# A change to a kernel

A Trainium2 kernel in raw Bass. Each change is traced through the code before it is run; then its result is given, and at the end why.

## The inputs

From the reference program:

~~~python
D_MODEL = 1024
BATCH = 1
SEQ = 1024
DEPTH = 2
N_MIXERS = 2
EPS = 1e-6
ATTN_HEADS = 16
ATTN_KV_HEADS = 4
ATTN_HEAD_DIM = D_MODEL // ATTN_HEADS
ATTN_GROUP = ATTN_HEADS // ATTN_KV_HEADS
WINDOW = 128
BLOCK = 128
ROPE_THETA = 500000.0
ROPE_DIM = ATTN_HEAD_DIM // 4
Q_W = ATTN_HEADS * ATTN_HEAD_DIM
KV_W = ATTN_KV_HEADS * ATTN_HEAD_DIM
MEM_LEN = 256
MEM_HEADS = 4
MEM_HEAD_DIM = 128
MEM_W = MEM_HEADS * MEM_HEAD_DIM
LRU_WIDTH = D_MODEL
LRU_BLOCKS = 8
LRU_BLOCK_DIM = LRU_WIDTH // LRU_BLOCKS
LRU_C = 8.0
CONV_WIDTH = 4
CONV_LEFT = (CONV_WIDTH - 1) // 2
ATTN_IN_W = Q_W + 2 * KV_W + MEM_W
LRU_IN_W = 2 * LRU_WIDTH + MEM_W
MIX_OUT_W = Q_W + MEM_W
D_FF = 4 * D_MODEL
NEG = -1e30
DEPTH_2 = 1
CHUNK = 64
GLA_HEADS = 4
GLA_DK = D_MODEL // 2
GLA_DV = D_MODEL
GLA_HEAD_DK = GLA_DK // GLA_HEADS
GLA_HEAD_DV = GLA_DV // GLA_HEADS
GATE_RANK = 16
GATE_TAU = 16.0
POOL_WIDTH = D_MODEL
POOL_WINDOWS = (2, 4, 8, 16)
POOL_GROUPS = len(POOL_WINDOWS)
N_BRANCHES = 2
def setup_inputs(seed=0):
    out = dict(first_inputs(seed))
    for name, value in second_inputs(seed + 1).items():
        if name != "x":
            out[name + "_2"] = value
    return out
def setup_inputs(seed=0):
    import zlib
    import numpy as np
    out = dict(_drawn_inputs(seed))
    spreads = {}
    factors = {'mem_norm': 4.922, 'attn_sinks': 8.0, 'lru_ba': 28.822, 'lru_bx': 6.35}
    for name, (base, spread) in spreads.items():
        noise = np.random.default_rng([zlib.crc32(name.encode()), seed]).standard_normal(out[name].shape)
        drawn = base * np.exp(spread * noise) if base else spread * noise
        out[name] = __import__('jax').numpy.asarray(drawn.astype(out[name].dtype))
    for name, factor in factors.items():
        out[name] = (out[name] * factor).astype(out[name].dtype)
    return out
~~~

## The kernel

This version passes the check below. Parts that the changes do not touch are left out, as marked.

~~~python
from contextlib import ExitStack, contextmanager
import numpy as np
import concourse.bass as bass
from concourse import mybir
F32 = mybir.dt.float32
F32R = mybir.dt.float32r
I32 = mybir.dt.int32
ALU = mybir.AluOpType
ACT = mybir.ActivationFunctionType
AX_X = mybir.AxisListType.X
P = 128
D = 1024
S = 1024
KT = D // P
NBLK = S // P
MEM = 256
MEM_HEADS = 4
HEADS = 16
EARLY = 6
# ... lines 20 to 22 left out
MEM_SCALE = 128 ** -0.5
# ... lines 24 to 35 left out
WINDOWS = (2, 4, 8, 16)
# ... lines 37 to 43 stand in the diff
PHASES += [("gla", 4 * HEAD_JOBS, "act"), ("pool", 8, "act"), ("gate_b", 8, "act"),
           ("proj_a", 8, "dve"), ("proj_b", 8, "dve"), ("out", 8, "dve")]
START, BASE, PREV = {}, {}, {}
_n, _done, _before = 0, {"act": 0, "dve": 0}, None
for _name, _count, _eng in PHASES:
    START[_name], BASE[_name], PREV[_name] = _n, dict(_done), _before
# ... lines 50 to 52 left out
N_JOBS = _n
# ... lines 54 to 60 stand in the diff
    return KT * sum(n not in LATE for n in NORMS[1:NORMS.index(name)])
VCOLS, _at = {}, 0
for _name, _n in (("mix_norm", 16), ("mlp_norm", 16), ("mem_norm", 8), ("final_norm", 8), ("sinks", 16),
# ... lines 64 to 75 left out
        self.eng, self.sem, self.turn, self.per, self.n = eng, sem, None, 0, 0
    def link(self, ins):
        ins.then_inc(self.sem, 1)
        self.n += 1
        self.eng.wait_ge(self.sem, self.n if self.turn is None else self.turn * self.per + self.n)
# ... lines 81 to 88 left out
def build(nc, xT, memT, pos, wjobs, lru_w, alpha_w, alpha_up, pool_w, vec, const, masks, pair_masks, inv_count,
          ln_rows, scratch, gate_tiles, kv_tiles, out):
    with ExitStack() as ctx:
        base = (nc.sbuf_base + 31) // 32 * 32
        def sb(name, shape, dt, at):
            return nc.alloc_sbuf_tensor_at(name, shape, dt, offset=base + at)
        def sem(name):
            return ctx.enter_context(nc.semaphore(name))
        KB = 1024
        X_AT, H_AT, U_AT, W_AT, R_AT = 0, 32 * KB, 96 * KB, 160 * KB, 184 * KB
        X = sb("X", [P, KT, S], F32, X_AT)
        Hhi = sb("Hhi", [P, KT, S], F32R, H_AT)
        Hlo = sb("Hlo", [P, KT, S], F32R, H_AT + 32 * KB)
# ... lines 102 to 106 left out
        T = sb("T", [P, 2, S], F32, R_AT)
        MK = sb("MK", [P, MEM_HEADS, MEM], F32, R_AT + 8 * KB)
        MV = sb("MV", [P, 2, MEM_HEADS, P], F32, R_AT + 12 * KB)
# ... lines 110 to 112 left out
        O_sb = sb("O_sb", [P, 2, P], F32, R_AT + 19 * KB + 832)
        probsT = sb("probsT", [P, 2, 3 * P], F32, R_AT + 20 * KB + 832)
        squares = sb("squares", [P, 2, S], F32, H_AT + 48 * KB)
        acc = sb("acc", [P, S], F32, H_AT + 56 * KB)
# ... lines 117 to 122 stand in the diff
        MK1 = sb("MK1", [P, MEM_HEADS, MEM], F32, U_AT + 12 * KB)
        MV1 = sb("MV1", [P, 2, MEM_HEADS, P], F32, U_AT + 16 * KB)
        mixed = sb("mixed", [P, KT, S], F32, U_AT + 32 * KB)
# ... lines 126 to 133 left out
        probs = sb("probs", [P, 2, 3 * P], F32, X_AT + 29 * KB)
# ... lines 135 to 146 stand in the diff
        dec = sb("dec", [P, S], F32, U_AT + 24 * KB)
# ... lines 148 to 174 left out
        both = sb("both", [P, KT, S], F32, H_AT)
# ... lines 176 to 187 left out
        G = ctx.enter_context(nc.psum_tensor("G", [P, 2, S], F32))
# ... lines 189 to 193 left out
        def vcol(name, i):
            return vecs[:, VCOLS[name] + i:VCOLS[name] + i + 1]
# ... lines 196 to 200 left out
        job_done = sem("job_done")
        evac = {"act": sem("evac_act"), "dve": sem("evac_dve")}
# ... lines 203 to 206 left out
        x_saved = sem("x_saved")
        mem_in, mem_ready = sem("mem_in"), sem("mem_ready")
        kv_saved, kv_in = sem("kv_saved"), sem("kv_in")
        pos_in, masks_in, pads = sem("pos_in"), sem("masks_in"), sem("pads")
        out_done = sem("out_done")
        norm_s = {k: sem(f"norm_{k}") for k in ("sq", "acc", "ssq", "var", "r", "t", "hi", "lo")}
        def attn_sems(name):
            return {k: sem(f"{name}_{k}") for k in ("sc", "mx", "pr", "pt", "pc", "pv", "os", "ot", "oc")}
        attns = {n: attn_sems(n) for n in ("am", "aw")}
# ... lines 216 to 220 left out
        early_hi, early_lo = sem("early_hi"), sem("early_lo")
        lw_in = [sem("lw_in0"), sem("lw_in1")]
        l_dec, l_xc, l_mm, l_sig, l_exp, l_a2, l_e, l_sq, l_ix, l_h, l_sum, l_y = (
            sem("l_" + k) for k in ("dec", "xc", "mm", "sig", "exp", "a2", "e", "sq", "ix", "h", "sum", "y"))
        l_dx, l_de = sem("l_dx"), sem("l_de")
        g_in, g_low, g_lowc, g_z, g_abs, g_min, g_zero = (sem("g_" + k) for k in ("in", "low", "lowc", "z", "abs", "min", "zero"))
        g_diff, g_exp, g_dq, g_dk, g_w, g_keep = (sem("g_" + k) for k in ("diff", "exp", "dq", "dk", "w", "keep"))
        g_vt, g_vc, g_kt, g_kc, g_up, g_st, g_o, g_oc = (sem("g_" + k) for k in ("vt", "vc", "kt", "kc", "up", "st", "o", "oc"))
        g_s0 = sem("g_s0")
        g_cd, g_sq, g_ss, g_ssq, g_r, g_y = (sem("g_" + k) for k in ("cd", "sq", "ss", "ssq", "r", "y"))
# ... lines 231 to 236 stand in the diff
        o_tr, o_xt, o_ev, o_st, o_ag, o_sd, o_rs, o_ce, o_y = (
            sem("o_" + k) for k in ("tr", "xt", "ev", "st", "ag", "sd", "rs", "ce", "y"))
        ln_in, out_to = sem("ln_in"), [out_done, sem("out_done1")]
        def sums(width):
            return AUX[:, 0, 0:width] if width <= 512 else AUX[:, 0:2, :].rearrange("p a n -> p (a n)")
        def tile_of(t, m):
            return t[:, bass.ds(m, 1), :].rearrange("p a n -> p (a n)")
# ... lines 244 to 246 left out
        def wait_apart(eng, semaphore, value):
            eng.wait_ge(semaphore, value)
            eng.sem_inc(stood[eng], 1)
# ... lines 250 to 349 left out
        def _(pe):
# ... lines 351 to 356 left out
            def job_part(q, n, par, hi, lo, ready, kt=KT, width=S):
# ... lines 358 to 362 left out
                if c == 0 and ready is not None:
                    pe.wait_ge(*(ready(k) if callable(ready) else (ready[0], ready[1] + (k + 1))))
# ... lines 365 to 368 left out
                if q == kt * halves - 1:
                    mm.then_inc(job_done, 1)
# ... lines 371 to 379 stand in the diff
                    for par in range(2):
                        psum_waits(name, i * 2 + par, par)
                        job(i * 2 + (START[name] + par), par, hi, lo, ready, **kw)
                        if after:
                            after(i, par)
            def sum_squares(name, width):
# ... lines 386 to 392 stand in the diff
            def mem_phase(l):
                name = f"mem{l}"
                for half in range(2):
                    with pe.Fori(0, 2) as i:
                        for par in range(2):
# ... lines 398 to 403 left out
                            mm.then_inc(job_done, 1)
                            if half:
# ... lines 406 to 408 left out
                                for t in range(2):
# ... lines 410 to 416 stand in the diff
                    b, h = u // subs, u % subs
# ... lines 418 to 453 left out
                if (U - 2) % subs == subs - 1:
                    turn_result((U - 2) // subs)
                weigh(U - 1)
# ... lines 457 to 463 stand in the diff
                psum_waits(name, 0, 0)
                job(START[name], 0, Hhi, Hlo, (norm_s["lo"], tiles_before(f"nmix{l}")))
# ... lines 466 to 486 stand in the diff
                else:
# ... lines 488 to 497 left out
            def window():
                shift = 1 + BASE["k"]["act"] - START["k"]
                for par in range(2):
                    after = START["k"] + par + 1
                    def between():
# ... lines 503 to 526 left out
                def tile(g, par, last=False):
                    p = g * 2 + par
                    after = p + (START["q"] + 1)
# ... lines 530 to 533 left out
                    def between(u):
# ... lines 535 to 545 left out
            def project_out(l):
                name = f"wo_mixed{l}"
                def ready(k):
                    return (early_lo, EARLY * l + k + 1) if k < EARLY else (split_lo[l], k - EARLY + 1)
                if l:
                    for q in range(12, 16):
                        job_part(q, START[name], 0, Hhi, Hlo, ready)
                    psum_waits(name, 1, 1)
                    job(START[name] + 1, 1, Hhi, Hlo, ready)
                    with pe.Fori(1, 4) as i:
                        for par in range(2):
                            psum_waits(name, i * 2 + par, par)
                            job(i * 2 + (START[name] + par), par, Hhi, Hlo, ready)
# ... lines 559 to 561 left out
            def mlp(l):
# ... lines 563 to 567 left out
                        job(c * 16 + i * 2 + (n0 + par), par, Hhi, Hlo, (norm_s["lo"], tiles_before(f"nmlp{l}")))
                def down(c):
# ... lines 570 to 578 left out
                down(0)
                with pe.Fori(1, 4) as c:
                    with pe.Fori(0, 4) as i:
# ... lines 582 to 588 stand in the diff
                            mm = pe.matmul(AUX[:, 2 * g + c, :], lw[:, par, 2 * dr + g, :], xc[par][:, c * 512:(c + 1) * 512],
                                           start=True, stop=True)
# ... lines 591 to 609 stand in the diff
                block_of(6, 3, 0)
                block_of(7, 3, 1, ahead=False)
            def gla():
# ... lines 613 to 624 left out
                shift = 1 + a0 - START["gla"]
# ... lines 626 to 650 left out
                def head(h, last=False):
# ... lines 652 to 773 left out
            sum_squares("nmix0", S)
            mem_phase(1)
            mem_attention(0)
# ... lines 777 to 783 stand in the diff
            mlp(1)
            sum_squares("nfin", S)
# ... lines 786 to 792 left out
        def _(act):
# ... lines 794 to 800 left out
            def square(name, k, src, width=S):
                if k >= 2:
                    act.wait_ge(norm_s["acc"], KT * NORMS.index(name) + k - 1)
                act.activation(squares[:, k % 2, 0:width], src[:, k, :], ACT.Square).then_inc(norm_s["sq"], 1)
            def root(name, width=S):
                act.wait_ge(norm_s["ssq"], NORMS.index(name) + 1)
                act.activation(rstd[:, 0:width], sums(width), ACT.Sqrt, bias=eps_col, scale=1.0 / D).then_inc(norm_s["r"], 1)
# ... lines 808 to 819 stand in the diff
                    act.dma_start(pmask[:], pair_masks).then_inc(g_in, 16)
                root(name)
                for k in range(KT):
                    high(name, k)
            def empty(n, par, dst, width=S):
# ... lines 825 to 830 stand in the diff
                root("nmem", MEM)
                for m in range(4):
                    empty(START["mem0"] + m, m % 2, MK[:, m, :], MEM)
# ... lines 834 to 839 left out
                for k in range(KT):
                    empty(START["mem1"] + k, k % 2, MK1[:, k, :] if k < 4 else MT[:, k % 2, :], MEM)
                    high("nmix0", k)
                act.wait_ge(mvc, 8)
# ... lines 844 to 850 stand in the diff
                        act.wait_ge(s["pt"], i * U + (u - 1))
                    if u >= 4:
                        act.wait_ge(s["os"], i * NBLK + ((u - 4) // subs + 1))
                    wait_apart(act, s["mx"], i * U + (u + 1))
                    t = u % 4
                    negm = stat[:, 4 + t:5 + t]
                    if sink:
                        act.activation(stat[:, 12 + t:13 + t], sink(u % subs), ACT.Exp, bias=negm)
                        src = probs[:, u % 2, :]
                    else:
                        src = scored(par, u, nk * P)
                    act.activation(probs[:, u % 2, 0:nk * P], src, ACT.Exp, bias=negm, scale=scale,
                                   accum_out=stat[:, 8 + t:9 + t]).then_inc(s["pr"], 1)
                def copies(u):
                    act.wait_ge(s["pt"], i * U + (u + 1))
                    if u >= 2:
                        act.wait_ge(s["pv"], i * U + (u - 1))
                    act.copy(probsT[:, u % 2, 0:nk * P], AUX[:, 2, 0:nk * P]).then_inc(s["pc"], 1)
                def result(b):
                    wait_apart(act, s["ot"], i * NBLK + (b + 1))
                    act.copy(dst(b), G[:, par, 512:512 + P]).then_inc(s["oc"], 1)
                exp(0)
                for u in range(U):
                    if u + 1 < U:
                        exp(u + 1)
                    copies(u)
                    if u >= 2 and (u - 1) % subs == 0:
                        result((u - 2) // subs)
                if (U - 2) % subs == subs - 1:
                    result((U - 2) // subs)
                result(NBLK - 1)
            def mem_attention(l):
                name = f"mq{l}"
                if l:
                    act.wait_ge(l_y, 2 + 7)
# ... lines 886 to 895 stand in the diff
                    act.wait_ge(trig, n + 1)
# ... lines 897 to 908 left out
                with act.Fori(0, KV) as g:
                    for par in range(2):
                        empty(g * 2 + (START["q"] + par), par, T[:, 0, :])
                        attention(attns["aw"], g * 2 + par, par, 2, 3,
                                  lambda b: mixed[:, bass.ds(g * 2 + par, 1), b * P:(b + 1) * P].rearrange("p a n -> p (a n)"),
                                  SINK_SCALE, lambda h: dcol("sinks", g * 4 + (2 * par + h)))
            def project_out(l):
# ... lines 916 to 924 stand in the diff
                    act.copy(MOhi[:, k, :], mo[:, k, :]).then_inc(split_hi[l], 1)
                act.wait_ge(split_lo[l], KT - EARLY + MEM_HEADS)
                act.dma_start(X[:], xT if l == 0 else scratch[0]).then_inc(x_back[l], 16)
            def mlp(l):
                name = f"nmlp{l}"
                r = NORMS.index(name)
                for k in range(KT):
                    act.wait_ge(evac["dve"], 3 + BASE[f"wo_mem{l}"]["dve"] + k)
# ... lines 933 to 948 left out
                act.wait_ge(norm_s["ssq"], r + 1)
                act.activation(r2[:], sums(S), ACT.Sqrt, bias=eps_col, scale=1.0 / D).then_inc(norm_s["r"], 1)
# ... lines 951 to 954 left out
                        up(c, i)
# ... lines 956 to 968 stand in the diff
                    act.wait_ge(w_split, n)
                    act.wait_ge(w_loaded[par], i * 16 + 16)
                    wait_apart(act, job_done, n - 1)
                    act.copy(whi[:, par], wraw[:, par]).then_inc(w_hi, 1)
                def sigmoids(j, par, dr):
                    if dr == 0:
                        act.wait_ge(l_y, j + 1)
                    wait_apart(act, l_mm, j * 2 + (dr + 1))
                    for g, (dst, b) in enumerate(((rg[par], "lru_ba"), (ig[par], "lru_bx"))):
                        act.activation(dst[:, dr], AUX[:, 2 * g:2 * g + 2, :].rearrange("p a n -> p (a n)"),
                                       ACT.Sigmoid, bias=dcol(b, j + 8 * dr)).then_inc(l_sig, 1)
                def decays(j, par):
# ... lines 981 to 988 stand in the diff
                        act.activation(r, r, ACT.Tanh, scale=c).then_inc(l_exp, 1)
                def roots(j):
                    for dr in range(2):
# ... lines 992 to 999 stand in the diff
                        decays(jm1, 1 - par)
# ... lines 1001 to 1006 left out
                    if j1 is not None:
# ... lines 1008 to 1014 stand in the diff
                    block_of(i * 2 + 1, 1, i * 2, i * 2 + 2, True)
# ... lines 1016 to 1022 left out
            def gla():
# ... lines 1024 to 1046 left out
                def head(h, last=False):
                    n0 = h * HEAD_JOBS + START["gla"]
                    head = gsum[:, bass.ds(h, 1), :].rearrange("p a n -> p (a n)")
# ... lines 1050 to 1165 left out
            def layer_norm():
# ... lines 1167 to 1173 left out
                for t in range(NBLK):
# ... lines 1175 to 1177 left out
                    act.activation(ln_sd[:, t:t + 1], ln_mv[:, t, 1:2], ACT.Sqrt, bias=stat[:, 31:32]).then_inc(o_sd, 1)
# ... lines 1179 to 1181 left out
            act.wait_ge(norm_s["lo"], tiles_before("nmix0") + KT)
            act.dma_start(sin[:].bitcast(I32), pos).then_inc(pos_in, 16)
            act.dma_start(wmask[:], masks).then_inc(masks_in, 16)
            mem_attention(0)
# ... lines 1186 to 1193 stand in the diff
            project_out(1)
            mlp(1)
            norm("nfin", "down13")
            act.wait_ge(norm_s["lo"], tiles_before("nfin") + KT)
            act.dma_start(scratch[0], X[:]).then_inc(x2_saved, 16)
# ... lines 1199 to 1206 left out
        def _(dve):
# ... lines 1208 to 1216 left out
                    dve.tensor_copy(acc[:, 0:width], squares[:, 0, 0:width]).then_inc(norm_s["acc"], 1)
# ... lines 1218 to 1244 left out
                    dve.tensor_tensor(Hlo[:, k, :], T[:, k % 2, :], Hhi[:, k, :], ALU.subtract).then_inc(s["lo"], 1)
            def norm(name, gain, inplace=False):
                invert(name)
                split_norm(name, gain, inplace)
            def start():
# ... lines 1250 to 1255 left out
                def values(dst, m, turn):
                    dve.wait_ge(mvt, turn + 1)
                    dve.tensor_copy(dst[:, :, m, :], AUX[:, 2, 0:MEM].rearrange("p (t n) -> p t n", t=2)).then_inc(mvc, 1)
                for k in range(KT):
                    add_square("nmix0", k)
                for m in range(4):
# ... lines 1262 to 1268 stand in the diff
                    t = u % 4
                    mx, negm = stat[:, t:t + 1], stat[:, 4 + t:5 + t]
                    if sink and u >= 2:
                        dve.wait_ge(s["pt"], i * U + (u - 1))
                    wait_apart(dve, s["sc"], i * U + (u + 1))
                    if sink:
                        m = {0: 0, NBLK - 1: 2}.get(u // subs, 1)
                        chain.link(dve.tensor_tensor_reduce(probs[:, u % 2, :], scored(par, u, nk * P), wmask[:, m, :],
                                                            1.0, -3e38, ALU.add, ALU.max, mx))
                        dve.tensor_scalar(negm, mx, -scale, stat[:, 20 + u % subs:21 + u % subs], ALU.mult, ALU.min)\
                           .then_inc(s["mx"], 1)
                    else:
                        chain.link(dve.reduce_max(mx, scored(par, u, nk * P), AX_X))
                        dve.tensor_scalar(negm, mx, -scale, None, ALU.mult).then_inc(s["mx"], 1)
                def scale_out(b):
                    dve.wait_ge(s["pr"], i * U + (b + 1) * subs)
                    t = b * subs % 4
                    total = stat[:, 8 + t:8 + t + subs]
                    if sink:
                        chain.link(dve.tensor_tensor(total, total, stat[:, 12 + t:12 + t + subs], ALU.add))
                    inv = stat[:, 16 + t:16 + t + subs]
                    chain.link(dve.reciprocal(inv, total))
                    dve.wait_ge(s["pv"], i * U + (b + 1) * subs)
                    if b >= 2:
                        dve.wait_ge(s["ot"], i * NBLK + (b - 1))
                    dve.tensor_tensor(O_sb[:, b % 2, :].rearrange("p (h d) -> p h d", h=subs),
                                      AUX[:, 3, 0:P].rearrange("p (h d) -> p h d", h=subs),
                                      inv.rearrange("p (h a) -> p h a", a=1).broadcast_to([P, subs, dim]), ALU.mult)\
                       .then_inc(s["os"], 1)
                if sink:
                    for h in range(subs):
                        chain.link(dve.tensor_scalar(stat[:, 20 + h:21 + h], sink(h), -1.0, None, ALU.mult))
                peak(0)
                peak(1)
                for u in range(U):
                    if u and u % subs == 0:
                        scale_out(u // subs - 1)
                    if u + 2 < U:
                        peak(u + 2)
                scale_out(NBLK - 1)
# ... lines 1309 to 1315 stand in the diff
                c1 = 6.28125
# ... lines 1317 to 1358 left out
            def add_last_to_x(phase, name):
# ... lines 1360 to 1371 stand in the diff
                    dve.wait_ge(norm_s["hi"], tiles_before(name) + k + 1)
                    dve.scalar_tensor_tensor(Hlo[:, k, :], X[:, k, :], gain(k), Hhi[:, k, :], ALU.mult, ALU.subtract)\
                       .then_inc(norm_s["lo"], 1)
                    dve.wait_ge(norm_s["sq"], r + k + 1)
                    if k == 0:
                        dve.tensor_copy(acc_late[:], T[:, 0, :]).then_inc(norm_s["acc"], 1)
                    else:
                        dve.tensor_tensor(acc_late[:], acc_late[:], T[:, k % 2, :], ALU.add).then_inc(norm_s["acc"], 1)
                    dve.wait_ge(norm_s["acc"], r + k + 1)
# ... lines 1381 to 1405 left out
            def mlp(l):
# ... lines 1407 to 1432 left out
                dve.wait_ge(norm_s["var"], NORMS.index(f"nmlp{l}") + 1)
                dve.tensor_tensor(r2[:], r2[:], r2[:], ALU.mult).then_inc(late_r2, 1)
# ... lines 1435 to 1438 left out
                with dve.Fori(1, 3) as c:
# ... lines 1440 to 1450 stand in the diff
                chain.link(dve.tensor_scalar(c, s, 0.0, None, ALU.max))
                dve.wait_ge(l_de, 1)
                chain.link(dve.tensor_scalar(z, e, 2.0, None, ALU.add))
# ... lines 1454 to 1472 stand in the diff
                        ins = dve.scalar_tensor_tensor(x, xb[:, tap:tap + S], dcol("conv_w", j + 8 * tap), x, ALU.mult, ALU.add)
                        if tap < 3:
                            chain.link(ins)
                        else:
                            ins.then_inc(l_xc, 1)
# ... lines 1478 to 1481 left out
                def behind(j, par, between=None):
# ... lines 1483 to 1491 left out
                    for dr in range(2):
                        dve.wait_ge(l_sq, j * 2 + (dr + 1))
                        dve.wait_ge(l_ix, j * 2 + (dr + 1))
# ... lines 1495 to 1497 left out
                        else:
                            chain.link(dve.tensor_tensor_scan(r[:, 1, ::-1], av[:, 1, ::-1], i[:, 1, ::-1], 0.0,
# ... lines 1500 to 1518 stand in the diff
                    block_of(i * 2 + 2, 0, i * 2 + 1)
# ... lines 1520 to 1522 left out
            def gla():
                dve.wait_ge(job_done, START["gla"])
# ... lines 1525 to 1634 left out
            def layer_norm():
# ... lines 1636 to 1642 left out
                for t in range(NBLK):
# ... lines 1644 to 1659 left out
                    dve.reciprocal(ln_sd[:, t:t + 1], ln_sd[:, t:t + 1]).then_inc(o_rs, 1)
                    dve.wait_ge(o_rs, t + 1)
# ... lines 1662 to 1674 stand in the diff
            mlp(1)
            norm("nfin", lambda k: vcol("final_norm", k), inplace=True)
# ... lines 1677 to 1720 left out
def kernel(**inputs):
# ... lines 1722 to 1725 left out
    for l in range(2):
# ... lines 1727 to 1730 left out
        else:
            xb, gate, mq = np.split(w, [1024, 2048], axis=1)
# ... lines 1733 to 1772 left out
    scratch = nc.dram_tensor("scratch", (1, P, KT, S), F32, kind="Internal").ap()
    out = nc.dram_tensor("out", (NBLK, P, D), F32, kind="ExternalOutput").ap()
    gate_tiles = nc.dram_tensor("gate_tiles", (16, P, S), F32, kind="Internal").ap()
    kv_tiles = nc.dram_tensor("kv_tiles", (2, P, MEM_HEADS * MEM), F32, kind="Internal").ap()
# ... lines 1777 to 1781 left out
~~~

## The check

Each version is built for the chip and then run in the instruction-level simulator with its race detector on. The run must end, and the outputs must be finite and agree with the reference within bounds. A version can fail by a data race, a semaphore race, a deadlock, NaN or inf, wrong values, a read of memory that it has not written, or a refusal by the build. The simulator fills memory that was never written with NaN and refuses most reads of bytes that still belong to an earlier tile.

## Change 1, to the kernel above

~~~diff
--- before.py
+++ after.py
@@ -37,7 +37,7 @@
 PHASES = [("mem0", 8, "act"), ("mem1", 8, "act")]
 for _l in range(2):
     PHASES += [("mq0", 4, "act"), ("k", 2, "act"), ("v", 2, "act"), ("q", 8, "act")] if _l == 0 else \
-              [("lru", 16, "act"), ("mq1", 4, "act")]
+              [("lru", 16, "dve"), ("mq1", 4, "dve")]
     PHASES += [(f"wo_mixed{_l}", 8, "dve"), (f"wo_mem{_l}", 8, "dve")]
     for _c in range(4):
         PHASES += [(f"up{_l}{_c}", 8, "act"), (f"down{_l}{_c}", 8, "dve")]
@@ -54,7 +54,7 @@
 MEM_JOBS = START["mq0"]
 EVAC = {name: eng for name, _, eng in PHASES}
 NORMS = ["nmem", "nmix0", "nmlp0", "nmix1", "nmlp1", "nfin"]
-LATE = ("nmlp0", "nmlp1")
+LATE = ("nmlp0", "nmix1", "nmlp1")
 def tiles_before(name):
     return KT * (NORMS.index(name) - 1)
 def scaled_before(name):
@@ -117,6 +117,9 @@
         rstd = sb("rstd", [P, S], F32, H_AT + 60 * KB)
         acc_late = sb("acc_late", [P, S], F32, U_AT + 60 * KB)
         r2 = sb("r2", [P, S], F32, R_AT + 19 * KB + 832)
+        squares_1 = sb("squares_1", [P, 2, S], F32, R_AT + 8 * KB)
+        acc_1 = T[:, 1, :]
+        rstd_1 = sb("rstd_1", [P, S], F32, R_AT + 19 * KB + 832)
         eps_col = stat[:, 30:31]
         mraw = sb("mraw", [P, KT, MEM], F32, U_AT)
         MT = sb("MT", [P, 2, MEM], F32, U_AT + 8 * KB)
@@ -135,12 +138,15 @@
         lw = sb("lw", [P, 2, 4, P], F32, U_AT)
         xb = sb("xb", [P, S + 8], F32, U_AT + 4 * KB)
         xc = [sb("xc0", [P, S], F32, U_AT + 9 * KB), sb("xc1", [P, S], F32, U_AT + 13 * KB)]
-        decay_c = sb("decay_c", [P, 112], F32, U_AT + 17 * KB)
+        decay_c = sb("decay_c", [P, 80], F32, U_AT + 40 * KB)
+        decay_k = sb("decay_k", [P, 32], F32, R_AT + 17 * KB - 128)
         av = sb("av", [P, 2, S], F32, U_AT + 18 * KB)
         lt = [sb("lt0", [P, S], F32, U_AT + 26 * KB), T[:, 1, :]]
         rg = [sb("rg0", [P, 2, S], F32, X_AT), sb("rg1", [P, 2, S], F32, X_AT + 16 * KB)]
         ig = [sb("ig0", [P, 2, S], F32, X_AT + 8 * KB), sb("ig1", [P, 2, S], F32, X_AT + 24 * KB)]
         probs1 = sb("probs1", [P, 2, 2 * P], F32, U_AT + 30 * KB)
+        O_sb1 = sb("O_sb1", [P, 2, P], F32, U_AT)
+        probsT1 = sb("probsT1", [P, 2, 2 * P], F32, U_AT + KB)
         gsum = sb("gsum", [P, KV, S], F32, U_AT)
         gq = sb("gq", [P, S], F32, U_AT + 16 * KB)
         gk = sb("gk", [P, S], F32, U_AT + 20 * KB)
@@ -231,6 +237,7 @@
         p_in, p_m, p_pool, p_mm, p_used = sem("p_in"), sem("p_m"), sem("p_pool"), sem("p_mm"), sem("p_used")
         b_y = sem("b_y")
         late_r2, late_x = sem("late_r2"), sem("late_x")
+        l_gl = sem("l_gl")
         gates_out, gates_in = [sem("gates_out0"), sem("gates_out1")], [sem("gates_in0"), sem("gates_in1")]
         s_hi, s_lo, merged = sem("s_hi"), sem("s_lo"), sem("merged")
         x2_saved, x2_back = sem("x2_saved"), [sem(f"x2_back{c}") for c in range(4)]
@@ -371,9 +378,9 @@
             def job(n, par, hi, lo, ready, kt=KT, width=S):
                 for q in range(kt * (width // min(width, 512))):
                     job_part(q, n, par, hi, lo, ready, kt, width)
-            def next_part(q, n, par, shift, ready=None):
+            def next_part(q, n, par, shift, ready=None, eng="act"):
                 if q == 0:
-                    pe.wait_ge(evac["act"], n + shift)
+                    pe.wait_ge(evac[eng], n + shift)
                 job_part(q, n, par, Hhi, Hlo, ready)
             def jobs(name, count, hi, lo, ready, after=None, **kw):
                 with pe.Fori(0, count // 2) as i:
@@ -386,7 +393,7 @@
                 r = NORMS.index(name)
                 pe.wait_ge(norm_s["acc"], KT * r + KT)
                 half = min(width, 512)
-                total = acc_late if name in LATE else acc
+                total = acc_1 if name == "nmix1" else acc_late if name in LATE else acc
                 for c in range(width // half):
                     mm = pe.matmul(AUX[:, c, 0:half], ones, total[:, c * half:(c + 1) * half], start=True, stop=True)
                 mm.then_inc(norm_s["ssq"], 1)
@@ -410,7 +417,7 @@
                                     tr = pe.transpose(AUX[:, 2, t * P:(t + 1) * P], MT[:, par, t * P:(t + 1) * P], ident)
                                 tr.then_inc(mvt, 1)
                                 pe.wait_ge(mvc, i * 2 + (4 * l + 1 + par))
-            def attention(s, i, par, subs, nk, kop, vop, between, probs=probs):
+            def attention(s, i, par, subs, nk, kop, vop, between, probs=probs, probsT=probsT, O_sb=O_sb):
                 U = NBLK * subs
                 dim = P // subs
                 def scores(u):
@@ -457,7 +464,8 @@
                 turn_result(NBLK - 1)
             def mem_attention(l):
                 s, name = attns["am"], f"mq{l}"
-                shift = 1 + BASE[name]["act"] - START[name]
+                e = EVAC[name]
+                shift = 1 + BASE[name][e] - START[name]
                 if l:
                     pe.wait_ge(kv_in, 32)
                     pe.wait_ge(l_sig, 4 + 32)
@@ -466,21 +474,21 @@
                 def head_of(i, par, last=False):
                     head = i * 2 + par
                     after = head + (START[name] + 1)
-                    pe.wait_ge(evac["act"], i * 2 + (3 + BASE[name]["act"] + par))
+                    pe.wait_ge(evac[e], i * 2 + (3 + BASE[name][e] + par))
                     if not last:
-                        next_part(0, after, 1 - par, shift)
-                        next_part(1, after, 1 - par, shift)
+                        next_part(0, after, 1 - par, shift, eng=e)
+                        next_part(1, after, 1 - par, shift, eng=e)
                     def between(u):
                         if last:
                             for q in range(max(2 * u - 4, 0), max(2 * u - 2, 0)):
-                                next_part(q, after, 1 - par, shift, (early_lo, EARLY * l))
+                                next_part(q, after, 1 - par, shift, (early_lo, EARLY * l), e)
                         else:
                             for q in range(2 + 2 * u, min(4 + 2 * u, 16)):
-                                next_part(q, after, 1 - par, shift)
+                                next_part(q, after, 1 - par, shift, eng=e)
                     attention(s, head + MEM_HEADS * l, par, 1, 2,
                               lambda b: MK[:, bass.ds(head, 1), :].rearrange("p a n -> p (a n)"),
                               lambda b, t: MV[:, t, bass.ds(head, 1), :].rearrange("p a n -> p (a n)"), between,
-                              probs1 if l else probs)
+                              *((probs1, probsT1, O_sb1) if l else ()))
                 if l:
                     for head in range(MEM_HEADS):
                         head_of(head // 2, head % 2, head == MEM_HEADS - 1)
@@ -582,7 +590,7 @@
                         up(c, i)
                     down(c)
             def lru():
-                shift = 1 + BASE["lru"]["act"] - START["lru"]
+                shift = 1 + BASE["lru"]["dve"] - START["lru"]
                 def gates(par, dr):
                     for g in range(2):
                         for c in range(2):
@@ -591,19 +599,19 @@
                     mm.then_inc(l_mm, 1)
                 def block_of(j, i, par, ahead=True):
                     for q in range(16):
-                        next_part(q, j * 2 + (START["lru"] + 1), 1, shift)
+                        next_part(q, j * 2 + (START["lru"] + 1), 1, shift, eng="dve")
                     pe.wait_ge(l_xc, j + 1)
                     pe.wait_ge(lw_in[par], i * 16 + 16)
                     pe.wait_ge(l_sig, j * 4 + 4)
                     gates(par, 0)
                     if ahead:
                         for q in range(16):
-                            next_part(q, j * 2 + (START["lru"] + 2), 0, shift)
+                            next_part(q, j * 2 + (START["lru"] + 2), 0, shift, eng="dve")
                     pe.wait_ge(l_sig, j * 4 + 6)
                     gates(par, 1)
                 psum_waits("lru", 0, 0)
                 job(START["lru"], 0, Hhi, Hlo, (norm_s["lo"], tiles_before("nmix1")))
-                pe.wait_ge(evac["dve"], 2 + BASE["lru"]["dve"])
+                sum_squares("nmix1", S)
                 with pe.Fori(0, 3) as i:
                     for par in range(2):
                         block_of(i * 2 + par, i, par)
@@ -777,7 +785,6 @@
             window()
             project_out(0)
             mlp(0)
-            sum_squares("nmix1", S)
             lru()
             mem_attention(1)
             project_out(1)
@@ -808,12 +815,24 @@
             def high(name, k):
                 act.wait_ge(norm_s["t"], scaled_before(name) + k + 1)
                 act.copy(Hhi[:, k, :], T[:, k % 2, :]).then_inc(norm_s["hi"], 1)
+            def norm_mix1():
+                r = NORMS.index("nmix1")
+                for k in range(KT):
+                    act.wait_ge(evac["dve"], 3 + BASE["down03"]["dve"] + k)
+                    act.activation(Hhi[:, k, :], X[:, k, :], ACT.Copy, scale=vcol("mix_norm", 8 + k)).then_inc(norm_s["hi"], 1)
+                    if k >= 2:
+                        act.wait_ge(norm_s["acc"], KT * r + k - 1)
+                    act.activation(squares_1[:, k % 2, :], X[:, k, :], ACT.Square).then_inc(norm_s["sq"], 1)
+                act.dma_start(scratch[0], X[:]).then_inc(x_saved, 16)
+                act.wait_ge(norm_s["acc"], KT * r + KT)
+                act.dma_start(MK[:].rearrange("p a n -> p (a n)"), kv_tiles[0]).then_inc(kv_in, 16)
+                act.dma_start(MV[:].rearrange("p t a n -> p (t a n)"), kv_tiles[1]).then_inc(kv_in, 16)
+                act.wait_ge(norm_s["ssq"], r + 1)
+                act.activation(rstd_1[:], sums(S), ACT.Sqrt, bias=eps_col, scale=1.0 / D).then_inc(norm_s["r"], 1)
             def norm(name, phase):
                 for k in range(KT):
                     act.wait_ge(evac["dve"], 3 + BASE[phase]["dve"] + k)
                     square(name, k, X)
-                if name == "nmix1":
-                    act.dma_start(scratch[0], X[:]).then_inc(x_saved, 16)
                 if name == "nfin":
                     act.dma_start(alow_w[:], alpha_w).then_inc(g_in, 16)
                     act.dma_start(aup_w[:], alpha_up).then_inc(g_in, 16)
@@ -825,6 +844,8 @@
                 wait_apart(act, job_done, n + 1)
                 act.copy(dst, G[:, par, 0:width]).then_inc(evac["act"], 1)
             def start():
+                act.wait_ge(l_dec, 1)
+                act.activation(decay_c[:, 16:32], decay_c[:, 0:16], ACT.Exp, scale=-1.0).then_inc(l_de, 1)
                 act.wait_ge(mem_in, 16)
                 for k in range(KT):
                     square("nmem", k, mraw, MEM)
@@ -844,7 +865,7 @@
                 act.wait_ge(evac["act"], 2 + MEM_JOBS)
                 act.dma_start(kv_tiles[0], MK1[:].rearrange("p a n -> p (a n)")).then_inc(kv_saved, 16)
                 act.dma_start(kv_tiles[1], MV1[:].rearrange("p t a n -> p (t a n)")).then_inc(kv_saved, 16)
-            def attention(s, i, par, subs, nk, dst, scale, sink=None, probs=probs):
+            def attention(s, i, par, subs, nk, dst, scale, sink=None, probs=probs, probsT=probsT):
                 U = NBLK * subs
                 def exp(u):
                     if u >= 2:
@@ -886,10 +907,11 @@
                 with act.Fori(0, 2) as i:
                     for par in range(2):
                         head = i * 2 + par
-                        empty(i * 2 + (START[name] + par), par, T[:, 0, :])
+                        if l == 0:
+                            empty(i * 2 + (START[name] + par), par, T[:, 0, :])
                         attention(attns["am"], head + MEM_HEADS * l, par, 1, 2,
                                   lambda b: mo[:, bass.ds(head, 1), b * P:(b + 1) * P].rearrange("p a n -> p (a n)"),
-                                  MEM_SCALE, probs=probs1 if l else probs)
+                                  MEM_SCALE, None, *((probs1, probsT1) if l else ()))
             def window():
                 act.wait_ge(kv_saved, 32)
                 for n, t in enumerate((sin, cos)):
@@ -916,9 +938,6 @@
                 if l == 0:
                     act.wait_ge(attns["aw"]["oc"], KT * NBLK)
                 act.wait_ge(attns["am"]["oc"], (l + 1) * MEM_HEADS * NBLK)
-                if l == 0:
-                    act.dma_start(MK[:].rearrange("p a n -> p (a n)"), kv_tiles[0]).then_inc(kv_in, 16)
-                    act.dma_start(MV[:].rearrange("p t a n -> p (t a n)"), kv_tiles[1]).then_inc(kv_in, 16)
                 for k in range(EARLY, KT):
                     act.copy(Hhi[:, k, :], mixed[:, k, :]).then_inc(split_hi[l], 1)
                 for k in range(MEM_HEADS):
@@ -956,13 +975,7 @@
             def lru():
                 L0 = START["lru"]
                 act.nop().then_inc(l_sig, 4)
-                act.wait_ge(l_dec, 1)
-                act.activation(decay_c[:, 16:32], decay_c[:, 0:16], ACT.Exp, scale=-1.0).then_inc(l_de, 1)
                 def input_of(j, par):
-                    wait_apart(act, job_done, j * 2 + (L0 + 1))
-                    if not isinstance(j, int) or j:
-                        act.wait_ge(l_xc, j)
-                    act.copy(xb[:, 1:S + 1], G[:, 0, :]).then_inc(evac["act"], 1)
                     block = lru_w[bass.ds(j, 1)].rearrange("a p g n -> (a p) g n")
                     act.dma_start(lw[:, par], block).then_inc(lw_in[par], 16)
                 def high_of(n, i, par):
@@ -981,8 +994,8 @@
                     wait_apart(act, l_sig, j * 4 + 8)
                     act.wait_ge(l_y, j + 2)
                     for dr in range(2):
-                        c = decay_c[:, bass.ds(j + (80 + 8 * dr), 1)]
-                        twice = decay_c[:, bass.ds(j + (96 + 8 * dr), 1)]
+                        c = decay_k[:, bass.ds(j + 8 * dr, 1)]
+                        twice = decay_k[:, bass.ds(j + (16 + 8 * dr), 1)]
                         r = rg[par][:, dr]
                         act.activation(av[:, dr], r, ACT.Exp, scale=c).then_inc(l_exp, 1)
                         act.activation(lt[dr][:], r, ACT.Exp, scale=twice).then_inc(l_exp, 1)
@@ -992,8 +1005,8 @@
                         act.wait_ge(l_e, j * 2 + (dr + 1))
                         act.activation(lt[dr][:], lt[dr][:], ACT.Sqrt, scale=-1.0).then_inc(l_sq, 1)
                 def gelu(j):
-                    wait_apart(act, job_done, j * 2 + (L0 + 2))
-                    act.activation(tile_of(mixed, j), G[:, 1, :], ACT.Gelu_apprx_tanh).then_inc(evac["act"], 1)
+                    wait_apart(act, evac["dve"], j * 2 + (BASE["lru"]["dve"] + 4))
+                    act.activation(tile_of(mixed, j), tile_of(mixed, j), ACT.Gelu_apprx_tanh).then_inc(l_gl, 1)
                 def block_of(j, par, jm1, j1, j2):
                     if jm1 is not None:
                         sigmoids(jm1, 1 - par, 1)
@@ -1008,7 +1021,6 @@
                         input_of(j1, 1 - par)
                     if j2:
                         high_of(j * 2 + (L0 + 4), j + (L0 // 2 + 2), 0)
-                act.wait_ge(l_dx, 3)
                 input_of(0, 0)
                 block_of(0, 0, None, 1, True)
                 with act.Fori(0, 2) as i:
@@ -1186,8 +1198,7 @@
             window()
             project_out(0)
             mlp(0)
-            norm("nmix1", "down03")
-            act.wait_ge(norm_s["lo"], tiles_before("nmix1") + KT)
+            norm_mix1()
             act.wait_ge(x_saved, 16)
             lru()
             mem_attention(1)
@@ -1262,7 +1273,7 @@
                     values(MV, m, m)
                 invert("nmix0")
                 split_norm("nmix0", lambda k: vcol("mix_norm", k), also=lambda k: values(MV1, k - 4, k) if k >= 4 else None)
-            def attention(s, i, par, subs, nk, scale, sink):
+            def attention(s, i, par, subs, nk, scale, sink, O_sb=O_sb):
                 U = NBLK * subs
                 dim = P // subs
                 def peak(u):
@@ -1309,7 +1320,11 @@
             def mem_attention(l):
                 with chain.loop(2, 2 * NBLK * 2) as i:
                     for par in range(2):
-                        attention(attns["am"], i * 2 + (par + MEM_HEADS * l), par, 1, 2, MEM_SCALE, None)
+                        if l:
+                            dve.wait_ge(job_done, i * 2 + (START["mq1"] + par + 1))
+                            dve.tensor_tensor(T[:, 0, :], G[:, par, :], rstd_1[:], ALU.mult).then_inc(evac["dve"], 1)
+                        attention(attns["am"], i * 2 + (par + MEM_HEADS * l), par, 1, 2, MEM_SCALE, None,
+                                  *((O_sb1,) if l else ()))
             def angles():
                 dve.wait_ge(pos_in, 16)
                 turn = 2 * np.pi
@@ -1360,12 +1375,34 @@
                 for m in range(KT):
                     dve.wait_ge(job_done, START[phase] + m + 1)
                     dve.tensor_tensor(T[:, m % 2, :], G[:, m % 2, :], r2[:], ALU.mult).then_inc(late_x, 1)
-                    dve.wait_ge(late_x, (56 if name == "nfin" else 24) + m + 1)
+                    dve.wait_ge(late_x, 56 + m + 1)
                     dve.tensor_tensor(X[:, m, :], T[:, m % 2, :], X[:, m, :], ALU.add).then_inc(evac["dve"], 1)
                     if m:
                         add_square(name, m - 1)
                 add_square(name, KT - 1)
                 dve.wait_ge(evac["dve"], 2 + BASE[phase]["dve"] + KT)
+            def add_last_and_split():
+                r = KT * NORMS.index("nmix1")
+                def fold(k):
+                    dve.wait_ge(norm_s["hi"], tiles_before("nmix1") + k + 1)
+                    dve.scalar_tensor_tensor(Hlo[:, k, :], X[:, k, :], vcol("mix_norm", 8 + k), Hhi[:, k, :], ALU.mult,
+                                             ALU.subtract).then_inc(norm_s["lo"], 1)
+                    dve.wait_ge(norm_s["sq"], r + k + 1)
+                    if k == 0:
+                        dve.tensor_copy(acc_1, squares_1[:, 0, :]).then_inc(norm_s["acc"], 1)
+                    else:
+                        dve.tensor_tensor(acc_1, acc_1, squares_1[:, k % 2, :], ALU.add).then_inc(norm_s["acc"], 1)
+                    dve.wait_ge(norm_s["acc"], r + k + 1)
+                for m in range(KT):
+                    dve.wait_ge(job_done, START["down03"] + m + 1)
+                    dve.wait_ge(evac["dve"], 2 + BASE["down03"]["dve"] + m)
+                    dve.tensor_tensor(T[:, 0, :], G[:, m % 2, :], r2[:], ALU.mult).then_inc(late_x, 1)
+                    dve.wait_ge(late_x, 24 + m + 1)
+                    dve.tensor_tensor(X[:, m, :], T[:, 0, :], X[:, m, :], ALU.add).then_inc(evac["dve"], 1)
+                    if m:
+                        fold(m - 1)
+                fold(KT - 1)
+                dve.wait_ge(evac["dve"], 2 + BASE["down03"]["dve"] + KT)
             def add_and_split(phase, name, gain):
                 r = KT * NORMS.index(name)
                 def fold(k):
@@ -1440,11 +1477,14 @@
                     chunk(c)
                     scaled_to_x(c)
                 chunk(3)
-                add_last_to_x(f"down{l}3", "nmix1" if l == 0 else "nfin")
-            def lru():
+                if l:
+                    add_last_to_x("down13", "nfin")
+                else:
+                    add_last_and_split()
+            def decay_factors():
                 lam = vecs[:, VCOLS["lam"]:VCOLS["lam"] + 16]
                 e, z, z2, s = (decay_c[:, 16 * n:16 * n + 16] for n in (1, 2, 3, 4))
-                c = decay_c[:, 80:96]
+                c = decay_k[:, 0:16]
                 dve.tensor_scalar(s, lam, -1.0, None, ALU.mult).then_inc(l_dx, 1)
                 dve.wait_ge(l_dx, 1)
                 dve.tensor_tensor(decay_c[:, 0:16], lam, s, ALU.max).then_inc(l_dec, 1)
@@ -1454,19 +1494,23 @@
                 chain.link(dve.reciprocal(z, z))
                 chain.link(dve.tensor_tensor(z, z, e, ALU.mult))
                 chain.link(dve.tensor_tensor(z2, z, z, ALU.mult))
-                chain.link(dve.memset(s, 1.0 / 19))
-                for n in range(8, -1, -1):
-                    chain.link(dve.tensor_tensor(s, s, z2, ALU.mult))
-                    chain.link(dve.tensor_scalar(s, s, 1.0 / (2 * n + 1), None, ALU.add))
-                chain.link(dve.tensor_tensor(s, s, z, ALU.mult))
+                chain.link(dve.tensor_scalar(s, z2, 1.0 / 19, None, ALU.mult))
+                for n in range(8, 0, -1):
+                    chain.link(dve.scalar_tensor_tensor(s, s, 1.0 / (2 * n + 1), z2, ALU.add, ALU.mult))
+                chain.link(dve.scalar_tensor_tensor(s, s, 1.0, z, ALU.add, ALU.mult))
                 chain.link(dve.scalar_tensor_tensor(c, s, 2.0, c, ALU.mult, ALU.add))
-                dve.tensor_scalar(c, c, -8.0, None, ALU.mult).then_inc(l_dx, 1)
-                dve.wait_ge(l_dx, 2)
-                dve.tensor_scalar(decay_c[:, 96:112], c, 2.0, None, ALU.mult).then_inc(l_dx, 1)
+                chain.link(dve.tensor_scalar(decay_k[:, 16:32], c, -16.0, None, ALU.mult))
+                chain.link(dve.tensor_scalar(c, c, -8.0, None, ALU.mult))
+            def lru():
+                dve.wait_ge(norm_s["r"], NORMS.index("nmix1") + 1)
+                dve.reciprocal(rstd_1[:], rstd_1[:]).then_inc(norm_s["var"], 1)
+                dve.wait_ge(norm_s["var"], NORMS.index("nmix1") + 1)
                 dve.nop().then_inc(l_y, 2)
                 dve.wait_ge(pads, 2)
                 def convolve(j, par):
-                    dve.wait_ge(evac["act"], j * 2 + (BASE["lru"]["act"] + 3))
+                    dve.wait_ge(job_done, j * 2 + (START["lru"] + 1))
+                    dve.tensor_tensor(xb[:, 1:S + 1], G[:, 0, :], rstd_1[:], ALU.mult).then_inc(evac["dve"], 1)
+                    dve.wait_ge(evac["dve"], j * 2 + (BASE["lru"]["dve"] + 3))
                     x = xc[par][:]
                     chain.link(dve.tensor_scalar(x, xb[:, 0:S], dcol("conv_w", j), dcol("conv_b", j), ALU.mult, ALU.add))
                     for tap in range(1, 4):
@@ -1500,19 +1544,24 @@
                                                               ALU.mult, ALU.add))
                     dve.tensor_tensor(r[:, 0], r[:, 0], r[:, 1], ALU.add).then_inc(l_h, 1)
                     dve.wait_ge(l_h, j + 1)
-                    dve.wait_ge(evac["act"], j * 2 + (BASE["lru"]["act"] + 4))
+                    dve.wait_ge(l_gl, j + 1)
                     m = tile_of(mixed, j)
                     dve.tensor_tensor(m, r[:, 0], m, ALU.mult).then_inc(l_y, 1)
+                def gate_of(j):
+                    dve.wait_ge(job_done, j * 2 + (L0 + 2))
+                    dve.tensor_tensor(tile_of(mixed, j), G[:, 1, :], rstd_1[:], ALU.mult).then_inc(evac["dve"], 1)
                 def block_of(j, par, jm1, x_ahead=True, g_ahead=True):
                     convolve(j, par)
                     if x_ahead:
                         low_of(j * 2 + (L0 + 2), 0)
                     def between():
+                        gate_of(j)
                         if g_ahead:
                             low_of(j * 2 + (L0 + 3), 1)
                     behind(jm1, 1 - par, between)
                 L0 = START["lru"]
                 convolve(0, 0)
+                gate_of(0)
                 low_of(L0 + 3, 1)
                 with chain.loop(3, 14) as i:
                     block_of(i * 2 + 1, 1, i * 2)
@@ -1662,13 +1711,13 @@
                     dve.wait_ge(o_ce, 2 * t + 2)
                     dve.scalar_tensor_tensor(yn[:, par, :], yn[:, par, :], ln_sd[:, t:t + 1], ln_row[:, 1, :], ALU.mult,
                                              ALU.add).then_inc(o_y, 1)
+            decay_factors()
             start()
             angles()
             mem_attention(0)
             window()
             project_out(0)
             mlp(0)
-            norm("nmix1", lambda k: vcol("mix_norm", 8 + k))
             lru()
             mem_attention(1)
             project_out(1)
~~~

### Trace

**1. The hunks in order.**
- PHASES: `lru` and `mq1` move from evacuation by "act" to "dve".
- LATE gains `nmix1`.
- New `squares_1` (R_AT+8 KB, over MK/MV), `acc_1` (T[:,1]) and `rstd_1` (the bytes of `r2`).
- `decay_c` shrinks to 80 columns at U_AT+40 KB. `decay_k` is new at R_AT+17 KB-128, `O_sb1` and `probsT1` at U_AT. `l_gl` is new.
- PE: `next_part` takes `eng`; `sum_squares` picks `acc_1`; `mem_attention` and `lru` wait on the phase's engine; `sum_squares("nmix1")` moves behind lru job 0.
- ACT: `norm_mix1` replaces `norm`; the decay Exp moves to `start`; the kv load moves; `input_of` loses its copy; `gelu` works in place on `mixed`; `empty` is dropped for l=1.
- DVE: evacuates `mq1`, x and gate with a multiply by `rstd_1`; adds `add_last_and_split` and `decay_factors`; the polynomial is rewritten.

**2. Decay polynomial.** The old loop starts at 1/19, repeats s·z2 + 1/(2n+1) for n = 8..0, then multiplies by z. The new one is z2/19, then (s + 1/(2n+1))·z2 for n = 8..1, then (s+1)·z. These are equal. `decay_k[:,16:32]` takes c·(-16) before c becomes c·(-8), with `chain.link` between. ACT reads columns j+8dr and 16+j+8dr, which match. `decay_c` slices end at 80. The removed `act.wait_ge(l_dx, 3)` is covered: the DVE waits on its last link before every later increment ACT waits for. The wait for `vecs` and the neighbours of `decay_k` stand in omitted lines; no verdict rests on them.

**3. Norm counts.** nmix1 has r = 3. `hi` and `lo` start from tiles_before = 16, after nmix0 and nmlp0. `sq` and `acc` grow by 8; `ssq`, `r` and `var` by one. `t` no longer grows here, and `scaled_before("nfin")` drops to 8 through LATE. `late_x` is 24 before down03 and 56 before down13. All agree.

**4. Do the new norm buffers overwrite live data?** `squares_1` lies on MK and MV. Layer 0's attention ended before `project_out(0)`, where ACT waited for `oc`. The layer-1 load now comes after `act.wait_ge(norm_s["acc"], KT * r + KT)`, when the DVE has read all squares. `rstd_1` over `r2`: the last r2 read precedes `late_x` 32, which the DVE waits for before the last fold, and `ssq` follows. T[:,0] is rewritten only after the wait for evac 2+BASE+m. `Hhi` is written once down03 has an evacuated job, and the up03 jobs come earlier on PE. `X` feeds the scratch DMA, and `x_saved` precedes `lru()`. This closes.

**5. Do gates overwrite AUX under the Sqrt?** `act.nop().then_inc(l_sig, 4)` could fire before the Sqrt completes, since the Trainium skill's PSUM page says a nop's increment is no completion signal. PE also waits for `l_xc` 1, however, and `convolve(0)` runs behind the DVE's wait for `norm_s["r"]`. Closed.

**6. lru evacuation.** evac starts at 2. x_j raises it to BASE+2j+3 and gate_j to BASE+2j+4. PE job x_{j+1} waits for BASE+2j+3, and g_j for BASE+2j+2 (gate_{j-1}). At j=0, g_0 waits for BASE+2, all of down03. At j=3, x_4 waits for BASE+9, and `gelu(3)` for BASE+10. The last, g_7, waits for BASE+16, gate 6. xb reuse: x_{j+1} is issued behind PE's `l_xc, j + 1`, so the job_done that `convolve(j+1)` awaits follows the last tap of j. `gate_of(j)` stands in `between`, ahead of the `l_sq` waits; the printed sigmoids and decays of j-1 open ACT's block. No cycle appears in the printed lines.

**7. New attention buffers.** `O_sb1` and `probsT1` use bytes 0..3 KB of U, the place of `lw`. PE waits for `l_sig` 36 in `mem_attention(1)`, so all gates matmuls are done. The DVE chain per two heads is still 32 links, because the new multiply is unlinked.

**8. The mq1 evacuation and bank reuse.** Each head's final transposed block sits in PSUM until ACT runs `act.copy(dst(b), G[:, par, 512:512 + P]).then_inc(s["oc"], 1)`. The next job into that slot is started by the following head: `next_part(0, after, 1 - par, ...)`, then `next_part(1, ...)`, before its attention. Which half does part 1 write? The last head issues parts 0..11 with `early_lo`, and `project_out` does `range(12, 16)`, with EARLY = 6. So parts run two per k, and part 1 writes columns 512:1024, including 512:640.

Head 0, par 0: ACT's `result(7)` reads G[:,0,512:640] after `ot` 40 (i = 4, 4·8+8). PE issues that transpose in `turn_result(7)`, then enters head 1.

Head 1: PE waits for evac["dve"] ≥ BASE+4. Then `next_part(0, START+2, 0)` waits for BASE+3, already met, and `next_part(1)` writes G[:,0,512:1024].

What raises evac to BASE+4? The DVE's multiply for head 1, whose only new wait is `dve.wait_ge(job_done, ... + par + 1)`. It follows head 0's `scale_out(7)`, which waits for `pr`, `pv` and `ot` up to b-1 = 6 and never for `oc`.

**9. Does another edge carry ACT's final copy to PE?** In the old form it was evac["act"]: ACT ran `result(7)` of head 0 before `empty` for head 1 on its own strict FIFO, so evac of head 1 followed the copy. For l=1 that `empty` is gone and no `oc` wait was added. Job START+2 is issued with no `ready`, so it does not wait for `norm_s["lo"]` either. A PE wait for `oc` in the omitted body of `turn_result` would naturally guard that function's own rewrite; at head 1 it would come after parts 0 and 1. The printed end of attention, `turn_result(NBLK - 1)`, has no wait behind it. Thus ACT's read and PE's write of the same bank have no printed order. The long DVE multiply may make the copy win in time, but nothing enforces it.

**10. The remaining reuses.** Head 2's part 1 against head 1's final copy has the same gap. For the last head, parts begin at u=3, so the early rewrite does not arise in the same form. wo_mixed1 job 1 follows parts 12..15, which wait for `split_lo`; ACT feeds those after waiting for all `oc`. That closes. ACT's Exp reads of scores are safe, since `scale_out` waits for `pr`. T[:,0] is rewritten after the DVE waited for every `sc`.

**11. Weighing.** Counts, arithmetic and new buffers hold. The one open fault is the lost edge from ACT's eighth result copy to the next-but-one mq1 job in the same PSUM slot. It is an ordering fault, first met at head 1 of `mem_attention(1)`, which the race detector is likely to report. The reservation is the omitted attention body. The forecast is a data race on G.

Verdict before the run: it fails with a data race (chance of passing: 24 in 100).

### Result

The version failed with a data race.

~~~text
PsumBankConflict: PSUM bank conflict (core 0): PE WRITE(G) and the earlier Activation READ(G) both use PSUM bank 1, partitions 0-31, and nothing orders them: the earlier instruction is Activation instruction #874 and engine PE is only synchronized with Activation instructions through #873.
Prior Instruction I-10323 : ACT TensorCopy out=[dt.float32@mo_77_set:R[Activation_tmp_10328][[4096, 128], [1, 128]]] in=[dt.float32@G_set+512:[[2048, 128], [1, 128]]]  update:S[am_oc]++1
Current Instruction I-4539 :  PE Matmult out=[dt.float32@G_set+512:[[2048, 128], [1, 512]]] in=[dt.float32r@Hhi_50_set+512:[[8192, 128], [1, 512]], dt.float32r@whi_55_set:[[2048, 128], [1, 128]]] start_tensor_calc=True stop_tensor_calc=False tile_size=(128, 128) tile_position=(0, 0) 
~~~

## Trying a fix

Steps 8 and 9 found this fault. The `am_oc` copy, Activation #874, reads `G_set+512` in bank 1; the PE Matmult is part 1 of the next job there, and PE knows Activation only through #873. Heads 2 and 3 repeat the gap in alternate slots.

~~~diff
--- before.py
+++ after.py
@@ -476,4 +476,6 @@
                     after = head + (START[name] + 1)
                     pe.wait_ge(evac[e], i * 2 + (3 + BASE[name][e] + par))
+                    if l:
+                        pe.wait_ge(s["oc"], (head + MEM_HEADS) * NBLK)
                     if not last:
                         next_part(0, after, 1 - par, shift, eng=e)
~~~

Before heads 0 to 3 the wait asks for `oc` 32, 40, 48 and 56, exactly the copies of all earlier heads, so parts 0 and 1 follow them. PE has already issued the transposes those copies need, hence no cycle. Later `oc` increments need later PE transposes, so they are ordered after the wait. The remaining risk is a hidden fault at the layer-1 buffers or in omitted lines. Chance of passing: 80 in 100.

The patched version passed the check.

The pass confirms that the wait orders PE behind the copy; the patched version was not run on a chip. It cures the fault and keeps the DVE evacuation. It also holds back part 0, which writes the slot's other bank and so does not meet that copy. The wait for 32 at head 0 is redundant. "Heads 2 and 3 repeat the gap" guesses at left-out lines for head 3, whose parts start at u=2, likely behind an ACT wait. No run tested that head alone.

## Why change 1 failed

The Trainium skill's PSUM page gives the rule: TensorE and ScalarE on one bank and quadrant at once raise `PSUM_COLLISION`, with wrong reads. Before the change, the `evac["act"]` count that PE waited for also covered ACT's earlier result copy, by ACT's program order. The DVE's count says nothing of that copy.

On a chip, an overlap would raise that error and could give the copy wrong data; the kernel was not run there.

The trace in hindsight. Steps 8 and 9 decided it. One statement in step 10 is wrong: "parts begin at u=3"; `range(max(2 * u - 4, 0), max(2 * u - 2, 0))` gives parts 0 and 1 at u=2. Whether head 3 had a gap rests on the omitted attention body; the patched version waits for `oc` 56 at that head, covering head 2's copies. The same wait, at 48, covers the reuse at head 2 that step 10 named. The result settles step 9's doubt that an omitted wait might order the reported pair: none does. Step 6's claim of no cycle agrees with the patched version's run, which ended.

To carry over. When evacuation of a PSUM slot moves to another engine, check whether the old engine's count also ordered that engine's other accesses to the slot, here the reads of the result copies, before the next matmul into the bank.
